# A change to a kernel

A Trainium2 kernel in raw Bass. Each change is traced through the code before it is run; then its result is given, and at the end why.

## The inputs

From the reference program:

~~~python
D_MODEL = 1024
BATCH = 1
SEQ = 2048
DEPTH = 1
DEC_BATCH = 8
DEC_SEQ = 1
PAST_LEN = 16384
PAGE_SIZE = 128
HEAD_DIM = 128
RET_HEADS = 4
RET_W = RET_HEADS * HEAD_DIM
MLA_HEADS = 4
MLA_NOPE = 128
MLA_ROPE = 64
MLA_V = 128
MLA_W = MLA_HEADS * MLA_V
Q_LORA = 384
KV_LORA = 256
MEM_HEADS = 4
MEM_W = MEM_HEADS * HEAD_DIM
N_MEM = 256
D_MIX = RET_W + MLA_W + MEM_W
RET_CHUNK = 128
Q_BLOCK = 128
ROPE_BASE = 10000.0
EPS = 1e-6
MLA_SCALE = (MLA_NOPE + MLA_ROPE) ** -0.5
MEM_SCALE = HEAD_DIM ** -0.5
IN_SIZES = (RET_W, RET_W, RET_W, Q_LORA, KV_LORA, MLA_ROPE, MEM_W, D_MIX)
D_IN = RET_W * 3 + Q_LORA + KV_LORA + MLA_ROPE + MEM_W + D_MIX
kernel_name = 'hybrid_retention_mla_memory_step'
_drawn_inputs = setup_inputs
def setup_inputs(seed: int = 0) -> dict:
    key = jax.random.key(seed)
    ks = jax.random.split(key, 24)
    f32 = jnp.float32
    N_PAGES = PAST_LEN // PAGE_SIZE
    n_used = DEC_BATCH * N_PAGES
    N_PHYS = n_used + n_used // 4
    nrm = lambda k, shape, scale: jax.random.normal(k, shape, f32) * scale
    gain = lambda k, shape: 1.0 + 0.02 * jax.random.normal(k, shape, f32)
    perm = jax.random.permutation(ks[6], N_PHYS)
    page_table = perm[:n_used].reshape(DEC_BATCH, N_PAGES).astype(jnp.int32)
    return {
        'x_prompt': nrm(ks[0], (BATCH, SEQ, D_MODEL), 1.0),
        'x_sample': nrm(ks[1], (DEC_BATCH, DEC_SEQ, D_MODEL), 1.0),
        'mem_prompt': nrm(ks[2], (BATCH, N_MEM, D_MODEL), 1.0),
        'cache_ckv': nrm(ks[3], (DEPTH, N_PHYS, PAGE_SIZE, KV_LORA), 1.0),
        'cache_kpe': nrm(ks[4], (DEPTH, N_PHYS, PAGE_SIZE, MLA_ROPE), 1.0),
        'page_table': page_table,
        'state_ret': nrm(ks[5], (DEPTH, DEC_BATCH, RET_HEADS, HEAD_DIM, HEAD_DIM), 0.1),
        'cache_mem_k': nrm(ks[7], (DEPTH, DEC_BATCH, N_MEM, MEM_HEADS, HEAD_DIM), 1.0),
        'cache_mem_v': nrm(ks[8], (DEPTH, DEC_BATCH, N_MEM, MEM_HEADS, HEAD_DIM), 1.0),
        'norm_g': gain(ks[9], (DEPTH, D_MODEL)),
        'w_in': nrm(ks[10], (DEPTH, D_MODEL, D_IN), D_MODEL ** -0.5),
        'ret_gn_g': gain(ks[11], (DEPTH, RET_W)),
        'mla_qnorm_g': gain(ks[12], (DEPTH, Q_LORA)),
        'w_uq': nrm(ks[13], (DEPTH, Q_LORA, MLA_HEADS, MLA_NOPE + MLA_ROPE), Q_LORA ** -0.5),
        'w_uk': nrm(ks[14], (DEPTH, KV_LORA, MLA_HEADS, MLA_NOPE), KV_LORA ** -0.5),
        'mla_kvnorm_g': gain(ks[15], (DEPTH, KV_LORA)),
        'w_uv': nrm(ks[16], (DEPTH, KV_LORA, MLA_HEADS, MLA_V), KV_LORA ** -0.5),
        'mem_norm_g': gain(ks[17], (DEPTH, D_MODEL)),
        'w_mem_kv': nrm(ks[18], (DEPTH, D_MODEL, 2 * MEM_W), D_MODEL ** -0.5),
        'w_out': nrm(ks[19], (DEPTH, D_MIX, D_MODEL), D_MIX ** -0.5),
        'final_norm_g': gain(ks[20], (D_MODEL,)),
    }
def setup_inputs(seed=0):
    import zlib
    import numpy as np
    out = dict(_drawn_inputs(seed))
    spreads = {}
    factors = {'cache_ckv': 8.0,
     'cache_kpe': 8.0,
     'ret_gn_g': 71.991,
     'mla_qnorm_g': 8.0,
     'mla_kvnorm_g': 8.994,
     'mem_norm_g': 23.714,
     'final_norm_g': 25.174,
     'cache_mem_k': 7.934,
     'cache_mem_v': 6.682}
    for name, (base, spread) in spreads.items():
        noise = np.random.default_rng([zlib.crc32(name.encode()), seed]).standard_normal(out[name].shape)
        drawn = base * np.exp(spread * noise) if base else spread * noise
        out[name] = __import__('jax').numpy.asarray(drawn.astype(out[name].dtype))
    for name, factor in factors.items():
        out[name] = (out[name] * factor).astype(out[name].dtype)
    return out
~~~

## The kernel

This version passes the check below. Parts that the changes do not touch are left out, as marked.

~~~python
from contextlib import ExitStack
import numpy as np
import concourse.bass as bass
from concourse import mybir
F32 = mybir.dt.float32
F32R = mybir.dt.float32r
I32 = mybir.dt.int32
ALU = mybir.AluOpType
ACT = mybir.ActivationFunctionType
AX_X = mybir.AxisListType.X
RMAX = bass.bass_isa.ReduceOp.max
P = 128
D = 1024
# ... lines 14 to 20 left out
QL = 384
KVL = 256
NMEM = 256
MIX = 3 * HEADS * HD
W3 = HEADS * HD
# ... lines 26 to 29 left out
BLOCKS = SEQ // P
# ... lines 31 to 40 left out
class Room:
    def __init__(self, nc, ctx, tag):
        self.nc, self.ctx, self.tag, self.sems = nc, ctx, tag, []
        ctx.callback(self.clear)
    def sb(self, name, shape, dt=F32):
        return self.ctx.enter_context(self.nc.sbuf_tensor(f"{self.tag}_{name}", shape, dt))
    def ps(self, name, shape, dt=F32):
        return self.ctx.enter_context(self.nc.psum_tensor(f"{self.tag}_{name}", shape, dt))
    def sem(self, name):
        self.sems.append(self.nc.alloc_semaphore(f"{self.tag}_{name}"))
        return self.sems[-1]
# ... lines 52 to 108 left out
def project(nc, t):
    with ExitStack() as ctx:
# ... lines 111 to 121 left out
        kv = stage[:, :, :, :].rearrange("p b x n -> p b (x n)")
        with ExitStack() as early:
            def first(name, shape, dt=F32):
                return early.enter_context(nc.sbuf_tensor(f"pn_{name}", shape, dt))
# ... lines 126 to 129 left out
            ident = first("ident", [P, P])
# ... lines 131 to 150 left out
        st_out = [r.sem(f"st_out{j}") for j in range(2)]
# ... lines 152 to 163 left out
        with nc.Block() as block:
# ... lines 165 to 271 left out
            def _(act):
# ... lines 273 to 293 left out
                def split(s):
                    w = STRIPES[s][2]
                    act.wait_ge(w_in[s % 2], 16 * (MEM_STRIPES // 2 + s // 2 + 1))
                    if s == 1:
                        act.wait_ge(xn_ok, SAMPLE + 1)
                        act.wait_ge(kT_out, 16)
                    if s >= 2:
                        act.wait_ge(mm_ok, first_tile[s - 1])
                    act.copy(wh[s % 2][:, :, 0:w], raw[:, s % 2, :, 0:w]).then_inc(w_hi, 1)
# ... lines 303 to 349 left out
            def _(dve):
# ... lines 351 to 379 left out
                def split(s):
                    w = STRIPES[s][2]
                    dve.wait_ge(w_hi, s + 1)
                    dve.tensor_tensor(wl[s % 2][:, :, 0:w], raw[:, s % 2, :, 0:w], wh[s % 2][:, :, 0:w], ALU.subtract).then_inc(w_lo, 1)
                def rotate(n):
# ... lines 385 to 395 left out
                    for a in range(2):
                        last = dve.tensor_tensor(by_sin[:, :, a * half:(a + 1) * half], z[:, :, 1 - a, :],
# ... lines 398 to 456 left out
            def _(pe):
                def turn(b):
# ... lines 459 to 477 left out
                def memory_tile(n):
# ... lines 479 to 485 left out
                    mm.then_inc(mm_ok, 1)
                def key_tile(n):
# ... lines 488 to 495 left out
                    mm.then_inc(mm_ok, 1)
                def tile(s, n):
# ... lines 498 to 508 left out
                    mm.then_inc(mm_ok, 1)
                def sample_rows(s, u):
# ... lines 511 to 522 left out
                    if u == rows_at(s)[1]:
                        pe.wait_ge(row4_ok, s + 1)
                        if s >= 1:
                            pe.wait_ge(row_ok, s)
                        pe.matmul(ps_row[:, 0:w], parts[:, :], rows4[:, 0:w], start=True, stop=True).then_inc(row_ps, 1)
                pe.wait_ge(consts, 16)
# ... lines 529 to 539 left out
                pe.wait_ge(w_lo, 1)
                for u in range(BLOCKS):
# ... lines 542 to 545 left out
                    elif u == BLOCKS // 2 + 2:
                        turn(SAMPLE)
                    sample_rows(0, u)
                for s in range(1, len(STRIPES)):
                    pe.wait_ge(w_lo, s + 1)
# ... lines 551 to 555 left out
        self.sem = sem
    def start(self, eng):
        eng.sem_inc(self.sem, 2)
    def of(self, b, ago=0):
        return b + 3 - ago
BATCH4 = 4
BATCHES = BLOCKS // BATCH4
WIDE = BATCH4 * P
STAGES = 7
BANKS = 8
# ... lines 566 to 575 stand in the diff
            if i + 1 < BATCHES and 0 <= m - TURN_AFTER < len(TURNS_OF):
                tiles.append(("turn", i + 1, TURNS_OF[m - TURN_AFTER]))
    act, dve, at = Count(), Count(), Count(-1)
    free, high, low, stage = [], [], [], []
    for what, i, k in tiles:
        if k == "kp":
            high.append(act.up())
            low.append(None)
            free.append(("act", act.at))
            stage.append(None)
        elif what == "turn":
            high.append(act.up())
            low.append(dve.up())
            free.append(("dve", dve.at))
            stage.append(None)
        elif k in ("pe0", "pe1"):
            high.append(None)
            low.append(None)
            free.append(("dve", dve.up()))
            stage.append(None)
        elif k in ("pe0s", "pe1s"):
            free.append(("dve", dve.up()))
            high.append(act.up())
            low.append(dve.up())
            stage.append(at.up())
        else:
            high.append(act.up())
            low.append(dve.up())
            free.append(("dve", dve.at))
            stage.append(at.up())
    return tiles, free, high, low, stage
class Begin:
    def __init__(self, nc, ctx, early):
        def sb(to, name, shape, dt=F32R):
# ... lines 610 to 617 stand in the diff
        zc = r.sb("zc", [P, 2, BATCH4, QL + KVL + ROPE])
# ... lines 619 to 629 stand in the diff
        square = r.sb("square", [P, QL], mybir.dt.bfloat16)
        square_kv = r.sb("square_kv", [P, KVL], mybir.dt.bfloat16)
        total = r.sb("total", [P, 2, 2, BATCH4])
        stat = r.sb("stat", [P, 3, 2, BATCH4])
# ... lines 634 to 637 left out
        k_sin = r.sb("k_sin", [P, BATCH4, ROPE])
        k_parts = r.sb("k_parts", [P, BATCH4, 2, ROPE], F32R)
        xT = r.sb("xT", [P, 2, 2, 5, WIDE], F32R)
        kpT = r.sb("kpT", [P, 2, WIDE], F32R)
# ... lines 642 to 648 stand in the diff
                               "kp_out").split()]
# ... lines 650 to 661 stand in the diff
            return int(k[-1]) + (3 if k[0:3] == "ckv" else 0)
        with nc.Block() as block:
            @block.sync
            def _(sp):
                first = t["s_zn"][0:WIDE, O_CQ:NAT].rearrange("(x p) n -> p x n", p=P)
                sp.dma_start(zc[:, 0, :, QL:], first[:, :, QL:]).then_inc(zk_in, 16)
# ... lines 668 to 674 stand in the diff
                sp.dma_start(raw_q[:, :, :, :].rearrange("p c h d -> p c (h d)"),
                             t["w_uq"].rearrange("a (c p) h d -> p (a c) (h d)", p=P)).then_inc(q_in, 16)
                for g, (what, i, k) in enumerate(tiles):
                    cols = slice(i * WIDE, (i + 1) * WIDE)
                    if k == "kp":
                        sp.wait_ge(act_ok, high[g])
                        sp.dma_start(t["s_kp"][:, cols], kpT[:, i % 2, :].bitcast(F32)).then_inc(kp_out, 16)
# ... lines 682 to 685 left out
                    of = st[:, o % STAGES, :, :].bitcast(F32)
                    sp.wait_ge(dve_ok, low[g])
                    if k[0] == "v":
                        x = i * BATCH4 + int(k[1])
                        to = t["s_v"][:, :, :, x * HD:(x + 1) * HD].rearrange("h p a d -> p a h d")
                        for a in range(2):
                            sp.dma_start(to[:, a, :, :], of[:, a, :].rearrange("p (h d) -> p h d", h=HEADS)).then_inc(st_out[o % STAGES], 16)
                    elif k[0] == "p":
# ... lines 694 to 702 stand in the diff
                    rows = slice(i * WIDE, (i + 1) * WIDE)
                    pool.dma_start(zc[:, i % 2, :, :], t["s_zn"][rows, O_CQ:NAT].rearrange("(x p) n -> p x n", p=P)).then_inc(z_in[i], 16)
                    pool.dma_start(rot[:, i % 2, :, :], t["c_rot"][rows, 2 * HD:].rearrange("(x p) n -> p x n", p=P)).then_inc(z_in[i], 16)
                def load_turned(i):
                    if i >= 2:
                        pool.wait_ge(dve_ok, free[index["prod", i - 2, "pe1s"]][1])
                    pool.dma_start(rotT[:, i % 2, :, :], t["c_rotT"][:, :, i * WIDE:(i + 1) * WIDE]).then_inc(rot_in[i % 2], 16)
                pool.wait_ge(k_in, 16)
# ... lines 711 to 713 left out
                for i in range(BATCHES):
                    pool.wait_ge(normed, i + 1)
                    rows = slice(i * WIDE, (i + 1) * WIDE)
# ... lines 717 to 720 left out
                    if i + 2 < BATCHES:
                        load(i + 2)
                        load_turned(i + 2)
                    if i == 2:
                        for k in ("k0", "q0", "pe0s"):
                            o = stage[index["prod", 0, k]]
                            pool.wait_ge(st_out[o % STAGES], landed(o))
                        pool.wait_ge(kp_out, 16)
                        pool.dma_start(begin.keys[:, :, :], t["s_k"][0, :, :, 0:WIDE]).then_inc(begin.arrived, 16)
                        pool.dma_start(begin.query[:, :, :], t["s_qn"][0, :, :, 0:WIDE]).then_inc(begin.arrived, 16)
                        for half in range(2):
# ... lines 732 to 737 stand in the diff
            @block.scalar
            def _(act):
                def squares(i, n):
                    act.wait_ge(z_in[i], 32 if i else 16)
                    if i >= 2:
                        act.wait_ge(normed, i - 1)
                    x, w = (slice(0, QL), QL) if n < BATCH4 else (slice(QL, QL + KVL), KVL)
                    act.wait_ge(sq_ok, squared(i) + n)
                    act.activation(square[:, 0:w], zc[:, i % 2, n % BATCH4, x], ACT.Square,
                                   accum_out=total[:, i % 2, n // BATCH4, n % BATCH4:n % BATCH4 + 1]).then_inc(sq_ok, 1)
                def high_part(g):
# ... lines 749 to 751 left out
                    if stage[g] is not None and stage[g] >= STAGES:
                        act.wait_ge(st_out[stage[g] % STAGES], landed(stage[g] - STAGES))
                    if k in ("pe0s", "pe1s"):
                        act.wait_ge(r_ok, 2 * i + int(k[2]) + 1)
                        act.copy(st[:, stage[g] % STAGES, 0, :], turned[:, :]).then_inc(act_ok, 1)
                        return
                    act.wait_ge(mm_ok, g + 1)
                    if k == "kp":
                        if i >= 2:
                            act.wait_ge(kp_out, 16 * (i - 1))
                        act.copy(kpT[:, i % 2, :], ps[:, g % BANKS, :]).then_inc(act_ok, 1)
                    elif what == "turn":
                        if i >= 2:
                            act.wait_ge(mm_ok, index["prod", i - 2, "pe1s"] + 1)
                        act.copy(xT[:, i % 2, 0, part(k), :], ps[:, g % BANKS, :]).then_inc(act_ok, 1)
                    else:
                        act.copy(st[:, stage[g] % STAGES, 0, :], ps[:, g % BANKS, :]).then_inc(act_ok, 1)
# ... lines 769 to 775 stand in the diff
                    high_part(g)
                    if what == "prod" and i + 1 < BATCHES and k in ("k0", "k1"):
                        for n in range(BATCH4):
                            squares(i + 1, BATCH4 * int(k[1]) + n)
                    if i == 0 and k == "cq2":
                        act.wait_ge(q_in, 16)
                        act.copy(w_n[:, 0, :, :, :], raw_q[:, :, :, 0:HD]).then_inc(w_hi, 1)
                    if what == "prod" and i == 0 and k == "v1":
                        act.copy(w_p[:, 0, 0, :, :, :], raw_q[:, :, :, HD:])
                        for n, here, there in halves:
                            last = act.copy(w_p[:, 0, 1, :, :, here], raw_q[:, :, :, HD + there.start:HD + there.stop])
                        last.then_inc(w_hi, 1)
            @block.vector
            def _(dve):
                link = linker(dve, chain)
                def root(i):
                    dve.wait_ge(sq_ok, squared(i + 1))
# ... lines 793 to 797 left out
                def first_root(a):
                    if a == 0:
                        dve.wait_ge(sq_ok, squared(1))
                    link(dve.tensor_scalar(stat[:, 0, a, :], total[:, 0, a, :], 1.0 / (KVL if a else QL), EPS, ALU.mult, ALU.add))
                    inverse_root(dve, link, stat[:, 0, a, :], stat[:, 1, a, :], stat[:, 2, a, :])
                def norm(i, n):
                    j = i % 2
                    if n == 0:
                        if i >= 1:
                            dve.wait_ge(mm_ok, index["turn", i - 1, "cq2"] + 1)
                        if i >= 2:
                            dve.wait_ge(new_out[j], 32 * (i // 2))
                        dve.wait_ge(gk_in, 16)
                        for x in range(BATCH4):
                            last = dve.scalar_tensor_tensor(ckvn[:, j, x, :], zc[:, j, x, QL:QL + KVL], stat[:, 1, 1, x:x + 1],
                                                            gains[:, QL:], ALU.mult, ALU.mult)
                        last.then_inc(ckv_ok, 1)
                    elif n == 1:
                        kp, half = zc[:, j, :, QL + KVL:], ROPE // 2
                        dve.wait_ge(rot0_in, 16)
# ... lines 818 to 822 left out
                        dve.tensor_tensor(k_parts[:, :, 1, :], kpe[:, j, :, :], k_parts[:, :, 0, :], ALU.subtract).then_inc(kp_ok, 1)
                    else:
                        dve.wait_ge(gq_in, 16)
                        for x in range((n - 2) * 2, (n - 1) * 2):
                            last = dve.scalar_tensor_tensor(cqn[:, x, :], zc[:, j, x, 0:QL], stat[:, 1, 0, x:x + 1], gains[:, 0:QL],
                                                            ALU.mult, ALU.mult)
                        if n == 3:
                            last.then_inc(normed, 1)
# ... lines 831 to 837 stand in the diff
                        dve.tensor_tensor(w_n[:, 1, :, :, :], raw_q[:, :, :, 0:HD], w_n[:, 0, :, :, :], ALU.subtract).then_inc(w_lo, 1)
                    else:
                        dve.tensor_tensor(w_p[:, 1, 0, :, :, :], raw_q[:, :, :, HD:], w_p[:, 0, 0, :, :, :], ALU.subtract)
                        for _, here, there in halves:
                            last = dve.tensor_tensor(w_p[:, 1, 1, :, :, here], raw_q[:, :, :, HD + there.start:HD + there.stop],
                                                     w_p[:, 0, 1, :, :, here], ALU.subtract)
                        last.then_inc(w_lo, 1)
                def low_part(g):
# ... lines 846 to 849 left out
                    if k in ("pe0", "pe1"):
                        dve.wait_ge(mm_ok, g + 1)
                        dve.wait_ge(rot_in[i % 2], 16 * (i // 2 + 1))
                        dve.tensor_tensor(by_cos[:, :], bank, rotT[:, i % 2, 0, :], ALU.mult).then_inc(dve_ok, 1)
                        return
                    if k in ("pe0s", "pe1s"):
                        dve.wait_ge(mm_ok, g + 1)
                        dve.tensor_tensor(by_sin[:, :], bank, rotT[:, i % 2, 1, :], ALU.mult).then_inc(dve_ok, 1)
                        dve.wait_ge(dve_ok, free[g][1])
                        dve.tensor_tensor(turned[:, :], by_cos[:, :], by_sin[:, :], ALU.add).then_inc(r_ok, 1)
                        dve.wait_ge(act_ok, high[g])
                        o = stage[g] % STAGES
                        dve.tensor_tensor(st[:, o, 1, :], turned[:, :], st[:, o, 0, :], ALU.subtract).then_inc(dve_ok, 1)
                        return
                    dve.wait_ge(act_ok, high[g])
                    if what == "turn":
                        dve.tensor_tensor(xT[:, i % 2, 1, part(k), :], bank, xT[:, i % 2, 0, part(k), :], ALU.subtract).then_inc(dve_ok, 1)
                    else:
                        o = stage[g] % STAGES
                        dve.tensor_tensor(st[:, o, 1, :], bank, st[:, o, 0, :], ALU.subtract).then_inc(dve_ok, 1)
                dve.wait_ge(zk_in, 16)
                for x in range(BATCH4):
                    kv = zc[:, 0, x, QL:QL + KVL]
# ... lines 873 to 891 left out
            def _(pe):
                THREE = ((0, 0), (1, 0), (0, 1))
                def turn(g):
                    _, i, k = tiles[g]
                    if k == "ckv0":
                        pe.wait_ge(ident_in, 16)
                        pe.wait_ge(ckv_ok, i + 1)
                    if k == "kp":
                        pe.wait_ge(kp_ok, i + 1)
                    if k == "cq0":
                        pe.wait_ge(normed, i + 1)
                    for x in range(BATCH4):
# ... lines 904 to 909 left out
                        mm = pe.transpose(ps[:, g % BANKS, x * P:(x + 1) * P], of, ident[:, :])
                    mm.then_inc(mm_ok, 1)
                def product(g):
                    _, i, k = tiles[g]
                    j = i % 2
                    if k == "k0":
                        pe.wait_ge(dve_ok, low[index["turn", i, "ckv1"]])
# ... lines 917 to 924 stand in the diff
                    out = ps[:, g % BANKS, :]
                    n = int(k[2 if k[0] == "p" else 1])
                    head = slice(n * P, (n + 1) * P)
                    chunks = range(2) if k[0] in "kv" else range(3)
                    steps = [(c, a, b) for c in chunks for a, b in THREE]
                    for c, a, b in steps:
                        first, last = (c, a, b) == steps[0], (c, a, b) == steps[-1]
                        if k[0] == "k":
                            mm = pe.matmul(out, w_k[:, a, c, head], xT[:, j, b, 3 + c, :], start=first, stop=last)
# ... lines 934 to 940 left out
                    mm.then_inc(mm_ok, 1)
                for g, (what, i, k) in enumerate(tiles):
                    if g >= BANKS:
                        who, count = free[g - BANKS]
                        pe.wait_ge(act_ok if who == "act" else dve_ok, count)
# ... lines 946 to 955 left out
class Ahead:
    def __init__(self, nc, ctx):
        def sb(name, shape, dt=F32R):
            return ctx.enter_context(nc.sbuf_tensor(f"ahead_{name}", shape, dt))
        self.raw = [sb(f"raw{c}", [P, 2, D], F32) for c in range(3)]
        self.wh, self.wl = [sb(n, [P, 2, D]) for n in ("wh", "wl")]
        self.cat, self.gate = [sb(n, [P, JC, P], F32) for n in ("cat", "gate")]
        self.ch, self.cl = [sb(n, [P, JC, P]) for n in ("ch", "cl")]
        self.w_in = [nc.alloc_semaphore(f"ahead_w_in{c}") for c in range(3)]
        self.gate_in, self.cat_in, self.w_hi, self.w_ok, self.silu_ok, self.gated_ok, self.hi_ok, self.lo_ok = [
            nc.alloc_semaphore(f"ahead_{n}") for n in "gate_in cat_in w_hi w_ok silu_ok gated_ok hi_ok lo_ok".split()]
        self.sems = self.w_in + [self.gate_in, self.cat_in, self.w_hi, self.w_ok, self.silu_ok, self.gated_ok, self.hi_ok, self.lo_ok]
JC = MIX // P
AHEAD_COLS = 5 * 2 * D + 4 * MIX
# ... lines 970 to 976 stand in the diff
                              for n, of in (("keys", begin.keys), ("query", begin.query), ("q_rot", begin.q_rot))]
        value = [[of_head("value", 0, j) for j in range(BATCHES)]]
        early.close()
        ahead = Ahead(nc, last)
        assert AHEAD_COLS == 4 * 2 * SEQ
        for name, of in (("keys", keys), ("query", query), ("q_rot", q_rot), ("value", value)):
# ... lines 983 to 989 stand in the diff
        ph = r.sb("ph", [P, RING, 2 * PAIR], F32R)
        pl = r.sb("pl", [P, RING, 2 * PAIR], F32R)
        cat = r.sb("cat", [P, 2, PAIR])
# ... lines 993 to 1000 stand in the diff
        cat_out = [r.sem(f"cat_out{j}") for j in range(2)]
        units = [(h, p) for h in range(HEADS) for p in range(PAIRS_Q)]
        def chunks(u, q):
# ... lines 1004 to 1006 left out
        for u in range(len(units)):
            mid = first_chunk[u][0] + len(chunks(u, 0))
            first_chunk[u][1] = mid
            first_chunk.append([mid + len(chunks(u, 1)), 0])
            first_group.append(first_group[-1] + units[u][1] + 1)
        steps = [(u, g) for u, (_, p) in enumerate(units) for g in range(0, p + 1, 2)]
# ... lines 1013 to 1018 left out
        def with_ends(items, nexts):
            for n, (what, u, (q, c)) in enumerate(items):
# ... lines 1021 to 1026 left out
        def order():
# ... lines 1028 to 1031 left out
            yield ("turn",) + steps[0]
            for k, (u, g) in enumerate(steps):
# ... lines 1034 to 1038 left out
                if k + 1 < len(steps):
                    yield ("turn",) + steps[k + 1]
# ... lines 1041 to 1044 left out
                    yield ("cat", u, 0)
        LAST = (HEADS - 1) * PAIRS_Q
        w_rows = t["w_out"].rearrange("a (j p) n -> p (a j) n", p=P)
        gate0 = ahead.gate[:, :, :]
# ... lines 1049 to 1055 stand in the diff
                                 cat[:, u % 2, :].rearrange("p (x q) -> p x q", x=2)).then_inc(cat_out[u % 2], 16)
                    if u == LAST:
                        sp.wait_ge(pv_ps, first_group[LAST])
                        for c in range(3):
                            sp.dma_start(ahead.raw[c][:, :, :], w_rows[:, 2 * c:2 * c + 2, :]).then_inc(ahead.w_in[c], 16)
                        sp.dma_start(gate0, t["s_zt"][W3:, 0:P].rearrange("(j p) q -> p j q", p=P)).then_inc(ahead.gate_in, 16)
                    if u == LAST + 1:
                        sp.wait_ge(cat_out[LAST % 2], 16 * (LAST // 2 + 1))
                        sp.dma_start(ahead.cat[:, :, :].rearrange("p j q -> p (j q)"), t["s_cat"][0, :, :]).then_inc(ahead.cat_in, 16)
# ... lines 1065 to 1067 left out
            def _(pool):
                for h in range(HEADS):
                    b = h % 2
                    if h >= 2:
                        pool.wait_ge(pv_ps, first_group[(h - 1) * PAIRS_Q])
# ... lines 1073 to 1078 stand in the diff
                            for half in range(2):
                                pool.dma_start(q_rot[b][j][half * ROPE:(half + 1) * ROPE, :, :],
                                               t["s_qp"][h * ROPE:(h + 1) * ROPE, :, cols]).then_inc(sem, 16)
                        if h == 0 and j >= 1:
                            pool.dma_start(kpT[j][:, :], t["s_kp"][:, cols]).then_inc(kp_in[j], 16)
                        pool.dma_start(value[b][j][:, :, :], t["s_v"][h, :, :, cols]).then_inc(v_in[b][j], 16)
            @block.vector
            def _(dve):
                link = linker(dve, chain)
                def score(u, q, n):
                    s, at = u % ROWS, first_chunk[u][q]
                    if u >= ROWS and (q, n) == (0, 0):
                        dve.wait_ge(pT_ps, first_group[u - ROWS + 1])
                    c, w = chunks(u, q)[n]
                    dve.wait_ge(s_ps, at + n + 1)
                    m = causal[:, 8 * P - w * P:] if n == len(chunks(u, q)) - 1 else causal[:, 0:w * P]
                    dve.tensor_tensor_reduce(out=row[:, s, q, c * P:(c + w) * P], in0=ps_s[:, (at + n) % 3, 0:w * P],
                                             in1=m, scale=1.0, scalar=-3.0e38, op0=ALU.add, op1=ALU.max,
                                             accum_out=chunk_max[:, s, q, n:n + 1]).then_inc(s_ok, 1)
                def bias(u, q):
                    s, n = u % ROWS, len(chunks(u, q))
                    dve.wait_ge(s_ok, first_chunk[u][q] + n)
                    link(dve.reduce_max(soft[:, s, q, 0:1], chunk_max[:, s, q, 0:n], AX_X))
                    dve.tensor_scalar(soft[:, s, q, 1:2], soft[:, s, q, 0:1], -MLA_SCALE, None, ALU.mult).then_inc(bias_ok, 1)
                def normalise(u, q):
                    s = u % ROWS
                    n = (2 * units[u][1] + q + 1) * P
                    dve.wait_ge(exp_ok, 2 * u + q + 1)
                    link(dve.reciprocal(soft[:, s, q, 3:4], soft[:, s, q, 2:3]))
                    dve.tensor_scalar(row[:, s, q, 0:n], row[:, s, q, 0:n], soft[:, s, q, 3:4], None, ALU.mult).then_inc(row_ok, 1)
                def low_part(u, g):
                    n = first_group[u] + g
# ... lines 1111 to 1117 stand in the diff
                    elif what == "exp":
                        bias(u, n)
                    elif what == "norm":
                        normalise(u, n)
                        if (u, n) == (len(units) - 4, 1):
                            dve.wait_ge(ahead.w_hi, 1)
                            dve.tensor_tensor(ahead.wl[:, :, :], ahead.raw[0][:, :, :], ahead.wh[:, :, :], ALU.subtract)\
                               .then_inc(ahead.w_ok, 1)
                        elif (u, n) == (len(units) - 1, 1):
                            dve.wait_ge(ahead.cat_in, 16)
                            dve.wait_ge(ahead.silu_ok, 1)
                            dve.tensor_tensor(ahead.cat[:, :, :], ahead.cat[:, :, :], gate0, ALU.mult).then_inc(ahead.gated_ok, 1)
                    elif what == "turn":
                        for g in groups(u, n):
                            low_part(u, g)
                        if (u, n) == (len(units) - 1, 4):
                            dve.wait_ge(ahead.hi_ok, 1)
                            dve.wait_ge(ahead.gated_ok, 1)
                            dve.tensor_tensor(ahead.cl[:, :, :], ahead.cat[:, :, :], ahead.ch[:, :, :], ALU.subtract)\
                               .then_inc(ahead.lo_ok, 1)
            @block.scalar
            def _(act):
                def exp(u, q):
                    s = u % ROWS
                    n = (2 * units[u][1] + q + 1) * P
                    act.wait_ge(bias_ok, 2 * u + q + 1)
                    act.activation(row[:, s, q, 0:n], row[:, s, q, 0:n], ACT.Exp, bias=soft[:, s, q, 1:2], scale=MLA_SCALE,
                                   accum_out=soft[:, s, q, 2:3]).then_inc(exp_ok, 1)
                def high_part(u, g):
                    n = first_group[u] + g
                    w = width(u, g)
                    act.wait_ge(pT_ps, n + 1)
                    if n >= RING:
                        act.wait_ge(pv_ps, n - RING + 1)
                    act.copy(ph[:, n % RING, 0:w], ps_p[:, n % RING, 0:w]).then_inc(ph_ok, 1)
                for what, u, n in order():
                    if what == "exp":
                        exp(u, n)
                        if (u, n) == (len(units) - 1, 1):
                            act.wait_ge(ahead.gate_in, 16)
                            act.activation(gate0, gate0, ACT.Silu).then_inc(ahead.silu_ok, 1)
                    elif what == "turn":
                        for g in groups(u, n):
                            high_part(u, g)
                        if (u, n) == (len(units) - 5, 2):
                            act.wait_ge(ahead.w_in[0], 16)
                            act.copy(ahead.wh[:, :, :], ahead.raw[0][:, :, :]).then_inc(ahead.w_hi, 1)
                        elif (u, n) == (len(units) - 1, 2):
                            act.wait_ge(ahead.gated_ok, 1)
                            act.copy(ahead.ch[:, :, :], ahead.cat[:, :, :]).then_inc(ahead.hi_ok, 1)
                    elif what == "cat":
                        act.wait_ge(pv_ps, first_group[u + 1])
                        if u >= 2:
                            act.wait_ge(cat_out[u % 2], 16 * (u // 2))
                        act.copy(cat[:, u % 2, :], ps_o[:, 0:PAIR]).then_inc(cat_ok, 1)
            @block.tensor
            def _(pe):
                arrived = set()
                def score(u, q, n):
                    h, p = units[u]
                    b = h % 2
                    for j in range(p // 2 + 1):
# ... lines 1180 to 1186 stand in the diff
                                    pe.wait_ge(kp_in[j], 16)
                    x = 2 * p + q
                    block = slice(x % BATCH4 * P, (x % BATCH4 + 1) * P)
                    xq, xr = query[b][x // BATCH4], q_rot[b][x // BATCH4]
                    c, w = chunks(u, q)[n]
                    at = first_chunk[u][q] + n
                    if at >= 3:
                        pe.wait_ge(s_ok, at - 2)
# ... lines 1195 to 1200 left out
                    pe.matmul(out, xr[:, 1, block], xp[:, of], start=False, stop=True).then_inc(s_ps, 1)
                def turn(u, g):
                    h, p = units[u]
                    n = first_group[u] + g
                    if g == 0:
                        pe.wait_ge(row_ok, 2 * u + 2)
                    if n >= RING:
                        pe.wait_ge(pl_ok, n - RING + 1)
# ... lines 1209 to 1214 left out
                    mm.then_inc(pT_ps, 1)
                def values(u, g):
# ... lines 1217 to 1219 left out
                    if g == 0 and u >= 1:
                        pe.wait_ge(cat_ok, u)
                    if ("v", h, g // 2) not in arrived:
                        arrived.add(("v", h, g // 2))
                        pe.wait_ge(v_in[b][g // 2], 16 * (h // 2 + 1))
                    pe.wait_ge(pl_ok, n + 1)
# ... lines 1226 to 1235 left out
                    mm.then_inc(pv_ps, 1)
                for what, u, n in order():
                    if what == "score":
                        score(u, *n)
                    elif what == "turn":
                        for g in groups(u, n):
                            turn(u, g)
                    elif what == "values":
# ... lines 1244 to 1250 stand in the diff
        wh = r.sb("wh", [P, JC - 2, D], F32R)
        wl = r.sb("wl", [P, JC - 2, D], F32R)
        wraw = r.sb("wraw", [P, 2, 2, D])
        gain = r.sb("gain", [P, D])
        parts = r.sb("parts", [P, 2, DEC])
        cat = [ahead.cat, r.sb("cat1", [P, JC, P])]
        gate = [ahead.gate, r.sb("gate1", [P, JC, P])]
        silu = r.sb("silu", [P, JC, P])
# ... lines 1259 to 1265 stand in the diff
        s_stat = r.sb("s_stat", [DEC, 4])
        ps = r.ps("ps", [P, 2, D])
        ps_g = r.ps("ps_g", [P, JC, DEC])
        ps_s = r.ps("ps_s", [P, 512])
        ps_f = r.ps("ps_f", [DEC, D])
        (consts, w_ok, chain, s_in, s_gate_ps, s_silu_ok, s_gated_ok, s_clear, s_mm, s_rows_ok, s_ps, s_chain, s_y_ok,
         s_out) = [r.sem(n) for n in ("consts w_ok chain s_in s_gate_ps s_silu_ok s_gated_ok s_clear s_mm s_rows_ok s_ps "
                                      "s_chain s_y_ok s_out").split()]
        w_in = ahead.w_in + [r.sem(f"w_in{c}") for c in range(3, JC // 2)]
# ... lines 1275 to 1277 left out
        w_hi = r.sem("w_hi")
        silu_ok, gated_ok, hi_ok, lo_ok, y_ps, h_ok, y_ok = [
            Mark(r.sem(n)) for n in "silu_ok gated_ok hi_ok lo_ok y_ps h_ok y_ok".split()]
        flat = "p j q -> p (j q)"
        y, x = ahead.raw[1], ahead.raw[2]
        raw = [ahead.raw[0][:, :, :], y[:, :, :], x[:, :, :], wraw[:, 0, :, :], wraw[:, 1, :, :], ahead.raw[0][:, :, :]]
# ... lines 1284 to 1289 left out
        with nc.Block() as block:
            @block.sync
            def _(sp):
# ... lines 1293 to 1311 left out
                sp.dma_start(parts[:, :, :].rearrange("p n b -> p (n b)"), t["c_parts"][:, 0:2 * DEC]).then_inc(consts, 16)
                sp.dma_start(gain[:, :], t["final_norm_g"].unsqueeze(0).to_broadcast([P, D])).then_inc(consts, 16)
                sp.wait_ge(s_gate_ps, 1)
                load(1, 0, 1)
                sp.wait_ge(ahead.w_ok, 1)
# ... lines 1317 to 1324 left out
                sp.dma_start(s_x, t["x_sample"].rearrange("b s d -> (b s) d")).then_inc(consts, 16)
# ... lines 1326 to 1429 left out
            def _(pe):
# ... lines 1431 to 1447 left out
                def body(b, i, j, first=False):
                    pe.wait_ge(lo_ok.sem, lo_ok.of(b))
                    pe.wait_ge(h_ok.sem, h_ok.of(b, 2))
                    for c in range(JC):
# ... lines 1452 to 1457 left out
                        high, low = (ahead.wh[:, c, :], ahead.wl[:, c, :]) if c < 2 else (wh[:, c - 2, :], wl[:, c - 2, :])
# ... lines 1459 to 1481 left out
QUADS = 4
# ... lines 1483 to 1498 left out
def sample_attention_and_retention(nc, t, keep):
    with ExitStack() as ctx:
        r = Room(nc, ctx, "sa")
        index, q32, ident, pull, low = keep.index, keep.q32, keep.ident, keep.pull, keep.low
# ... lines 1503 to 1549 left out
        normed = m.sb("normed", [P, HEADS, HD])
# ... lines 1551 to 1574 left out
        with nc.Block() as block:
# ... lines 1576 to 1629 left out
            def _(dve):
# ... lines 1631 to 1634 left out
                def turn(g, n):
# ... lines 1636 to 1682 left out
                def new_state(b):
                    dve.wait_ge(out_ps, b + 1)
                    dve.wait_ge(st_ps, b + 1)
                    for h in range(HEADS):
                        last = dve.scalar_tensor_tensor(state[:, h, :], state[:, h, :], S_DEC[h], bank_b[:, h, :], ALU.mult, ALU.add)
# ... lines 1688 to 1985 left out
class Keep:
    def __init__(self, nc, ctx):
        def sb(name, shape, dt=F32):
            return ctx.enter_context(nc.sbuf_tensor(f"keep_{name}", shape, dt))
        self.index = sb("index", [P, STEPS], I32)
        self.q32 = sb("q32", [P, SETS, 3 * QUADS, QR])
        self.ident = sb("ident", [P, P])
        self.pull = sb("pull", [P, QUADS, QUADS * ROWS_Q])
        self.low = sb("low", [P, 2, SETS])
# ... lines 1995 to 1997 left out
def sample_prepare(nc, t, keep):
    with ExitStack() as ctx:
        r = Room(nc, ctx, "sp")
        index, q32, ident, low0 = keep.index, keep.q32, keep.ident, keep.low[:, 0, :]
# ... lines 2002 to 2008 left out
        w_uk = r.sb("w_uk", [P, 2, HEADS, HD])
# ... lines 2010 to 2049 left out
        q_in = r.sb("q_in", [P, 3, QUADS, HEADS * DEC])
# ... lines 2051 to 2066 left out
        with nc.Block() as block:
# ... lines 2068 to 2128 left out
            def _(dve):
                link = linker(dve, chain)
                def rotate(x, h, d, c, s, out_view):
                    half = d // 2
                    for a in range(2):
                        lo, hi = slice(a * half, (a + 1) * half), slice((1 - a) * half, (2 - a) * half)
                        dve.tensor_tensor(cos[:, 0:h, lo], x[:, :, lo], c[:, lo].unsqueeze(1).to_broadcast([DEC, h, half]), ALU.mult)
                        last = dve.tensor_tensor(sin[:, 0:h, lo], x[:, :, hi], s[:, lo].unsqueeze(1).to_broadcast([DEC, h, half]),
# ... lines 2137 to 2139 left out
                def new_state(b):
                    dve.wait_ge(outer_ps, b + 1)
                    for h in range(HEADS):
                        last = dve.scalar_tensor_tensor(state[:, b, h, :], state[:, b, h, :], G[h],
# ... lines 2144 to 2187 left out
                for s in range(3):
                    last = dve.tensor_tensor(prod[:, s, :, :], q4[:, s, :, :],
# ... lines 2190 to 2414 left out
def shape_tables():
# ... lines 2416 to 2425 left out
    causal = np.zeros((P, 8 * P), f)
# ... lines 2427 to 2429 left out
    row, col = i[:, None, None, None], np.arange(ROWS_Q)[None, None, None, :]
# ... lines 2431 to 2456 left out
OUTPUTS = (("y_prompt", (1, SEQ, D)), ("y_sample", (DEC, 1, D)), ("new_ckv_p", (1, 1, SEQ, KVL)),
# ... lines 2458 to 2465 left out
def build(nc, arrays):
    t = {name: nc.dram_tensor(name, shape, dt, kind="ExternalInput").ap() for name, (shape, dt) in arrays.items()}
    t.update((name, nc.dram_tensor(name, shape, F32, kind="ExternalOutput").ap()) for name, shape in OUTPUTS)
    t.update((name, nc.dram_tensor(name, shape, F32, kind="Internal").ap()) for name, shape in SCRATCH + PARTS)
    project(nc, t)
    with ExitStack() as ctx:
        keep = Keep(nc, ctx)
        sample_prepare(nc, t, keep)
        sample_attention_and_retention(nc, t, keep)
    with ExitStack() as ctx, ExitStack() as last, ExitStack() as early:
# ... lines 2476 to 2482 stand in the diff
    nc = bacc.Bacc("TRN2", target_bir_lowering=False, num_devices=1)
    arrays = {name: np.ascontiguousarray(inputs[name]) for name in INPUTS}
    arrays.update(shape_tables())
# ... lines 2486 to 2488 left out
~~~

## The check

Each version is built for the chip and then run in the instruction-level simulator with its race detector on. The run must end, and the outputs must be finite and agree with the reference within bounds. A version can fail by a data race, a semaphore race, a deadlock, NaN or inf, wrong values, a read of memory that it has not written, or a refusal by the build. The simulator fills memory that was never written with NaN and refuses most reads of bytes that still belong to an earlier tile.

## Change 1, to the kernel above

~~~diff
--- before.py
+++ after.py
@@ -566,10 +566,11 @@
 TURNS_OF = ("ckv0", "ckv1", "kp", "cq0", "cq1", "cq2")
 PRODUCTS = tuple(f"{k}{n}" for k in "kvq" for n in range(HEADS)) + ("pe0", "pe0s", "pe1", "pe1s")
 TURN_AFTER = 10
+LAST_PRODUCTS = [k for k in PRODUCTS if k[0] in "kv"] + [k for k in PRODUCTS if k[0] == "p"] + [k for k in PRODUCTS if k[0] == "q"]
 def prepare_plan():
     tiles = [("turn", 0, k) for k in TURNS_OF[0:2]]
     for i in range(BATCHES):
-        for m, k in enumerate(PRODUCTS):
+        for m, k in enumerate(PRODUCTS if i + 1 < BATCHES else LAST_PRODUCTS):
             tiles.append(("prod", i, k))
             if i == 0 and k == "k3":
                 tiles = tiles + [("turn", 0, k) for k in TURNS_OF[2:]]
@@ -610,8 +611,12 @@
             return to.enter_context(nc.sbuf_tensor(f"begin_{name}", shape, dt))
         self.ident = sb(ctx, "ident", [P, P], F32)
         self.kpT = sb(ctx, "kpT", [P, WIDE])
+        self.causal = sb(ctx, "causal", [P, 8 * P], F32)
         self.keys, self.query, self.q_rot = [sb(early, n, [P, 2, WIDE]) for n in ("keys", "query", "q_rot")]
         self.arrived = nc.alloc_semaphore("begin_arrived")
+        self.st_out = [nc.alloc_semaphore(f"begin_st_out{j}") for j in range(STAGES)]
+        self.landed = []
+        self.sems = [self.arrived] + self.st_out
 def prompt_latent_prepare(nc, t, begin):
     with ExitStack() as ctx:
         r = Room(nc, ctx, "lp")
@@ -619,11 +624,12 @@
         rot = r.sb("rot", [P, 2, BATCH4, 2 * ROPE])
         rotT = r.sb("rotT", [P, 2, 2, WIDE])
         raw_q = r.sb("raw_q", [P, 3, HEADS, HD + ROPE])
-        raw_k = r.sb("raw_k", [P, 2, W3])
+        raw_k = begin.causal[:, :].rearrange("p (c n) -> p c n", c=2)
         raw_v = r.sb("raw_v", [P, 2, W3])
+        w_k = r.sb("w_k", [P, 2, 2, W3], F32R)
+        st = r.sb("st", [P, STAGES, 2, WIDE], F32R)
         w_n = r.sb("w_n", [P, 2, 3, HEADS, HD], F32R)
         w_p = r.sb("w_p", [P, 2, 2, 3, HEADS, ROPE], F32R)
-        w_k = r.sb("w_k", [P, 2, 2, W3], F32R)
         w_v = r.sb("w_v", [P, 2, 2, W3], F32R)
         gains = r.sb("gains", [P, QL + KVL])
         ident = begin.ident
@@ -642,7 +648,6 @@
         by_cos = r.sb("by_cos", [P, WIDE])
         by_sin = r.sb("by_sin", [P, WIDE])
         turned = r.sb("turned", [P, WIDE])
-        st = r.sb("st", [P, STAGES, 2, WIDE], F32R)
         ps = r.ps("ps", [P, BANKS, 512])
         (zk_in, rot0_in, gk_in, gq_in, ident_in, k_in, v_in, q_in, chain, sq_ok, ckv_ok, kp_ok, normed, mm_ok, act_ok, dve_ok, w_hi, w_lo, r_ok, kp_out) = [
             r.sem(n) for n in ("zk_in rot0_in gk_in gq_in ident_in k_in v_in q_in chain sq_ok ckv_ok kp_ok normed mm_ok act_ok dve_ok w_hi w_lo r_ok "
@@ -650,12 +655,13 @@
         z_in = [r.sem(f"z_in{i}") for i in range(BATCHES)]
         rot_in = [r.sem(f"rot_in{j}") for j in range(2)]
         new_out = [r.sem(f"new_out{j}") for j in range(2)]
-        st_out = [r.sem(f"st_out{j}") for j in range(STAGES)]
+        st_out = begin.st_out
         tiles, free, high, low, stage = prepare_plan()
         index = {x: g for g, x in enumerate(tiles)}
         stored = [k for (_, _, k), o in zip(tiles, stage) if o is not None]
         def landed(o):
             return 16 * sum(2 if stored[n][0] == "v" else 1 for n in range(o % STAGES, o + 1, STAGES))
+        begin.landed = [landed(max(o for o in range(len(stored)) if o % STAGES == j)) for j in range(STAGES)]
         def squared(i):
             return max(2 * BATCH4 * i - BATCH4, 0)
         def part(k):
@@ -668,7 +674,7 @@
                 sp.dma_start(gains[:, QL:], t["mla_kvnorm_g"].to_broadcast([P, KVL])).then_inc(gk_in, 16)
                 sp.dma_start(ident[:, :], t["c_ident"]).then_inc(ident_in, 16)
                 sp.dma_start(zc[:, 0, :, 0:QL], first[:, :, 0:QL]).then_inc(z_in[0], 16)
-                sp.dma_start(raw_k[:, :, :], t["w_uk"].rearrange("a (c p) h d -> p (a c) (h d)", p=P)).then_inc(k_in, 16)
+                sp.dma_start(raw_k, t["w_uk"].rearrange("a (c p) h d -> p (a c) (h d)", p=P)).then_inc(k_in, 16)
                 sp.dma_start(gains[:, 0:QL], t["mla_qnorm_g"].to_broadcast([P, QL])).then_inc(gq_in, 16)
                 sp.dma_start(rot[:, 0, :, :], t["c_rot"][0:WIDE, 2 * HD:].rearrange("(x p) n -> p x n", p=P)).then_inc(rot0_in, 16)
                 sp.dma_start(raw_v[:, :, :], t["w_uv"].rearrange("a (c p) h d -> p (a c) (h d)", p=P)).then_inc(v_in, 16)
@@ -694,9 +700,6 @@
                         sp.dma_start(t["s_qp"][int(k[2]) * P:(int(k[2]) + 1) * P, :, cols], of).then_inc(st_out[o % STAGES], 16)
                     else:
                         sp.dma_start(t["s_k" if k[0] == "k" else "s_qn"][int(k[1]), :, :, cols], of).then_inc(st_out[o % STAGES], 16)
-                for o in range(len(stored) - STAGES, len(stored)):
-                    sp.wait_ge(st_out[o % STAGES], landed(o))
-                sp.wait_ge(kp_out, 16 * BATCHES)
             @block.gpsimd
             def _(pool):
                 def load(i):
@@ -732,6 +735,8 @@
                             pool.dma_start(begin.q_rot[half * ROPE:(half + 1) * ROPE, :, :], t["s_qp"][0:ROPE, :, 0:WIDE])\
                                 .then_inc(begin.arrived, 16)
                         pool.dma_start(begin.kpT[:, :], t["s_kp"][:, 0:WIDE]).then_inc(begin.arrived, 16)
+                        pool.wait_ge(w_lo, 1)
+                        pool.dma_start(begin.causal[:, :], t["c_causal"]).then_inc(begin.arrived, 16)
                 for j in range(2):
                     pool.wait_ge(new_out[j], 32 * BATCHES // 2)
             halves = ((0, slice(0, ROPE // 2), slice(ROPE // 2, ROPE)), (1, slice(ROPE // 2, ROPE), slice(0, ROPE // 2)))
@@ -769,7 +774,7 @@
                 for n in range(BATCH4):
                     squares(0, n)
                 act.wait_ge(k_in, 16)
-                act.copy(w_k[:, 0, :, :], raw_k[:, :, :]).then_inc(w_hi, 1)
+                act.copy(w_k[:, 0, :, :], raw_k).then_inc(w_hi, 1)
                 act.wait_ge(v_in, 16)
                 act.copy(w_v[:, 0, :, :], raw_v[:, :, :]).then_inc(w_hi, 1)
                 for g, (what, i, k) in enumerate(tiles):
@@ -831,7 +836,7 @@
                 def weights(n):
                     dve.wait_ge(w_hi, n + 1)
                     if n == 0:
-                        dve.tensor_tensor(w_k[:, 1, :, :], raw_k[:, :, :], w_k[:, 0, :, :], ALU.subtract).then_inc(w_lo, 1)
+                        dve.tensor_tensor(w_k[:, 1, :, :], raw_k, w_k[:, 0, :, :], ALU.subtract).then_inc(w_lo, 1)
                     elif n == 1:
                         dve.tensor_tensor(w_v[:, 1, :, :], raw_v[:, :, :], w_v[:, 0, :, :], ALU.subtract).then_inc(w_lo, 1)
                     elif n == 2:
@@ -917,8 +922,9 @@
                         pe.wait_ge(w_lo, 1)
                     if k == "v0":
                         pe.wait_ge(w_lo, 2)
+                    if k in ("q0", "pe0"):
+                        pe.wait_ge(dve_ok, low[index["turn", i, "cq2"]])
                     if k == "q0":
-                        pe.wait_ge(dve_ok, low[index["turn", i, "cq2"]])
                         pe.wait_ge(w_lo, 3)
                     if k == "pe0":
                         pe.wait_ge(w_lo, 4)
@@ -970,7 +976,7 @@
 def prompt_latent_attention(nc, t, begin, early, last):
     with ExitStack() as ctx:
         r = Room(nc, ctx, "la")
-        r.sems.append(begin.arrived)
+        r.sems.extend(begin.sems)
         def of_head(name, b, j):
             return (early if b == 0 else ctx).enter_context(nc.sbuf_tensor(f"la_{name}{b}_{j}", [P, 2, WIDE], F32R))
         keys, query, q_rot = [[[of if j == 0 else of_head(n, 0, j) for j in range(BATCHES)]]
@@ -983,7 +989,7 @@
             of.append([of_head(name, 1, j) for j in range(BATCHES)])
         kpT = [begin.kpT] + [r.sb(f"kpT{j}", [P, WIDE], F32R) for j in range(1, BATCHES)]
         ident = begin.ident
-        causal = r.sb("causal", [P, 8 * P])
+        causal = begin.causal
         row = r.sb("row", [P, ROWS, 2, SEQ])
         chunk_max = r.sb("chunk_max", [P, ROWS, 2, CHUNK])
         soft = r.sb("soft", [P, ROWS, 2, 4])
@@ -993,8 +999,8 @@
         ps_s = r.ps("ps_s", [P, 3, 512])
         ps_p = r.ps("ps_p", [P, RING, 512])
         ps_o = r.ps("ps_o", [P, 512])
-        consts, chain, s_ps, s_ok, bias_ok, exp_ok, row_ok, pT_ps, ph_ok, pl_ok, pv_ps, cat_ok = [r.sem(n) for n in (
-            "consts chain s_ps s_ok bias_ok exp_ok row_ok pT_ps ph_ok pl_ok pv_ps cat_ok").split()]
+        chain, s_ps, s_ok, bias_ok, exp_ok, row_ok, pT_ps, ph_ok, pl_ok, pv_ps, cat_ok = [r.sem(n) for n in (
+            "chain s_ps s_ok bias_ok exp_ok row_ok pT_ps ph_ok pl_ok pv_ps cat_ok").split()]
         kp_in = [r.sem(f"kp_in{j}") for j in range(BATCHES)]
         in_ = [[r.sem(f"in{b}_{j}") for j in range(BATCHES)] for b in range(2)]
         v_in = [[r.sem(f"v_in{b}_{j}") for j in range(BATCHES)] for b in range(2)]
@@ -1049,7 +1055,6 @@
         with nc.Block() as block:
             @block.sync
             def _(sp):
-                sp.dma_start(causal[:, :], t["c_causal"]).then_inc(consts, 16)
                 for u, (h, p) in enumerate(units):
                     sp.wait_ge(cat_ok, u + 1)
                     sp.dma_start(t["s_cat"][2 * p:2 * p + 2, :, W3 + h * P:W3 + (h + 1) * P].rearrange("x p q -> p x q"),
@@ -1073,6 +1078,9 @@
                     for j in range(BATCHES):
                         cols = slice(j * WIDE, (j + 1) * WIDE)
                         sem = in_[b][j]
+                        if (h, j) == (0, BATCHES - 1):
+                            for o in range(STAGES):
+                                pool.wait_ge(begin.st_out[o], begin.landed[o])
                         if (h, j) != (0, 0):
                             pool.dma_start(keys[b][j][:, :, :], t["s_k"][h, :, :, cols]).then_inc(sem, 16)
                             pool.dma_start(query[b][j][:, :, :], t["s_qn"][h, :, :, cols]).then_inc(sem, 16)
@@ -1111,7 +1119,7 @@
                     w = width(u, g)
                     dve.wait_ge(ph_ok, n + 1)
                     dve.tensor_tensor(pl[:, n % RING, 0:w], ps_p[:, n % RING, 0:w], ph[:, n % RING, 0:w], ALU.subtract).then_inc(pl_ok, 1)
-                dve.wait_ge(consts, 16)
+                dve.wait_ge(begin.arrived, 96)
                 for what, u, n in order():
                     if what == "score":
                         score(u, *n)
@@ -1180,7 +1188,7 @@
                         if (h, j) not in arrived:
                             arrived.add((h, j))
                             if (h, j) == (0, 0):
-                                pe.wait_ge(begin.arrived, 80)
+                                pe.wait_ge(begin.arrived, 96)
                             else:
                                 pe.wait_ge(in_[b][j], 64 * (h // 2 + ((b, j) != (0, 0))))
                                 if h == 0:
@@ -1244,7 +1252,7 @@
                         for g in groups(u, n):
                             values(u, g)
     return ahead
-def merge(nc, t, ahead, ident):
+def merge(nc, t, ahead, ident, h):
     with ExitStack() as ctx:
         r = Room(nc, ctx, "mg")
         r.sems.extend(ahead.sems)
@@ -1259,7 +1267,6 @@
         gated = r.sb("gated", [P, JC, P])
         ch = [ahead.ch, r.sb("ch1", [P, JC, P], F32R)]
         cl = [ahead.cl, r.sb("cl1", [P, JC, P], F32R)]
-        h = r.sb("h", [P, D])
         stat = r.sb("stat", [P, 4])
         s_cat = r.sb("s_cat", [P, JC, DEC])
         s_silu = r.sb("s_silu", [P, JC, DEC])
@@ -2476,7 +2483,7 @@
         begin = Begin(nc, ctx, early)
         prompt_latent_prepare(nc, t, begin)
         ahead = prompt_latent_attention(nc, t, begin, early, last)
-        merge(nc, t, ahead, begin.ident)
+        merge(nc, t, ahead, begin.ident, begin.causal)
 def kernel(**inputs):
     import concourse.bacc as bacc
     from concourse.bass_utils import run_bass_kernel_spmd
~~~

### Trace

1. Hunks in order.
- `LAST_PRODUCTS`: batch 3 runs k, v, pe, q; shifts `index`, `stage`, banks.
- `Begin`: new `causal` [P, 1024] F32; `st_out` semaphores now owned by `begin`.
- `raw_k` becomes a view of `begin.causal`; `w_k` and `st` are allocated earlier in room "lp".
- `begin.landed`: final count per stage slot.
- SP load, ACT copy and DVE subtract use the `raw_k` view.
- Removed SP tail: waits on the last seven `st_out` and on `kp_out`.
- Pool at `i == 2`: `wait_ge(w_lo, 1)`, mask load into `begin.causal`, +16 on `arrived`.
- PE: `pe0` also waits for the cq2 low part.
- Attention: clears `begin.sems`, drops `consts`, waits `arrived` 96, pool waits `begin.landed` before (h, j) = (0, 3).
- `merge`: `h` is `begin.causal`.

2. Plan counts. Each batch stages 4 k + 4 v + 4 q + pe0s + pe1s = 14 tiles; 56 in all, o = 0..55. 14 is a multiple of 7, so batch 3 starts at slot 0. Batch 3: k0..k3 o = 42..45, v0..v3 46..49 (slots 4, 5, 6, 0), pe0s 50, pe1s 51, q0..q3 52..55 (slots 3..6). `begin.landed` takes o = 49..55. `landed` reads `stored`, so it follows the new order. Slot 0: batches 0 to 2 give k0 (1) + v3 (2) = 3 each, batch 3 the same, total 12 × 16 = 192, matching SP's DMAs. No turn tiles are inserted in batch 3 (`i + 1 < BATCHES`).

3. Does the reorder break a wait? In batch 3 pe0 precedes q0, and the new `k in ("q0", "pe0")` wait on `low[index["turn", 3, "cq2"]]` covers its `xT` read; that tile lies in batch 2's tail, so the count is reached. `r_ok` waits `2 * i + int(k[2]) + 1` = 7, 8, pe0s before pe1s as before. References to `index["prod", i - 2, "pe1s"]` reach only batches 0 and 1, where pe1s is still last.

4. `raw_k` as mask buffer. Shape [P, 2, 512] = [P, 2, W3]. Writer: SP DMA, `k_in`. Readers: ACT copy (`w_hi` 1), then DVE subtract after `w_hi >= 1`, raising `w_lo` to 1. Can the mask overwrite a live `raw_k`? `pool.wait_ge(w_lo, 1)` follows both reads; the four `w_lo` increments are all DVE's, in order n = 0..3. Closed. `w_lo` does not depend on Pool's batch 2 work, so no cycle.

5. `arrived`: keys, query, 2 × q_rot, kpT, causal = 6 × 16 = 96. Both waits use the full 96. DVE's first `score` reads `causal` after it.

6. Removed `kp_out` wait. ACT waits `kp_out >= 16 * (i - 1)`: at most 32, at i = 3; Pool waits 16. The kp stores of batches 2 and 3 (to 48, 64) are now waited for by no printed line. `kp_out` is an `r.sem` of "lp", cleared by `Room.clear` at exit, and attention's Pool reads `s_kp` columns for j = 1, 2, 3. Can a store still be in flight? kp tile 3 is the third turn in batch 2's tail; SP issues it before the stores of o = 40..55. The Trainium skill, "DMA: Bandwidth & Descriptors", states that completion is not FIFO per issuing engine in general, but that each engine's semaphore write is strongly ordered behind that engine's earlier writes. All these stores have 128 partitions, so all 16 engines take part. ACT's waits `landed(o - 7)` for o = 52..55 cover o = 45..48, issued after both kp stores. On the chip the kp data has then landed. No wait names `kp_out` 48 or 64, though, so in semaphore terms the increments are unordered with the clear, and the `s_kp` reads for j = 2, 3 have no direct edge. `Room.clear` and the block-exit behaviour are left out.

7. Stores left open at the end of prepare: o = 49..55, that is v3, pe0s, pe1s, q0..q3 of batch 3, reading `st` slots 0..6 and writing within columns 1536..2047 of `s_v`, `s_qp`, `s_qn`. DRAM readers: h = 0, j = 0..2 read columns below 1536, stored by o ≤ 41, covered by ACT's waits up to o = 48. At (0, 3) Pool waits all seven final counts, and every later load follows in Pool's program. The DRAM side of `st_out` is closed; the clear at the end of attention follows those waits.

8. SBUF side: `st` is freed while those DMAs may still read it. Who writes its bytes next? Offsets from the end of `begin.q_rot`, per partition, taking allocation as stacked in printed order: zc 2·4·704·4 = 22528; rot 4096; rotT 8192; raw_q 9216; raw_v 4096; w_k 8192; sum 56320 (55 KiB). `st` spans 55 to 83 KiB, slot s at 55 + 4s KiB.
Attention, same base: keys j = 1..3 at 0 to 12 KiB, query 12 to 24, q_rot 24 to 36, value 0..3 36 to 52. All early head-0 loads stay under 55 KiB. `early.close()` frees these plus `begin`'s 12 KiB, and `Ahead` (16384 words = 64 KiB) covers −12 to 52. Head-1 tiles follow: keys[1] 52 to 68, query[1] 68 to 84. These overlay `st`, and Pool loads them at h = 1, after the `begin.landed` waits. `kpT[1..3]`, `row`, `ph`, `pl`, `cat` start at 116 KiB, beyond `st`. The move of `st` thus places it under tiles written only after the waits. Closed, under the stacked layout.

9. The other DMA source, lp `kpT`. From 83 KiB: w_n 12, w_p 12, w_v 8, gains 2.5, squares 1.25 give about 119 KiB; the left-out tiles (ckvn 8, cqn 6, kpe 2 by their indexing, and k_cos 1), k_sin 1, k_parts 2, xT 40 put `kpT` near 179 to 183 KiB. Attention: kpT 116 to 122, `row` ROWS × 16 KiB. ROWS is left out; with 3, `row` ends at 170 and `ph`, `pl`, `cat` run on to about 188, with 4 `row` itself covers 178. Either way ACT or DVE writes these bytes early in attention, with no wait on `kp_out` 48 or 64. This is a write after an unwaited DMA read, a second exposure of step 6.

10. `merge`: `h` [P, D] = [P, 1024] F32 matches `causal`; last mask read is DVE's in the previous block. Space: `causal` replaces `raw_k`, attention's `causal` and `h`; no growth in these phases.

11. Weighing. `st_out`, `arrived`, the reorder and the aliasing close on printed lines. The kp stores of batches 2 and 3 lost their only wait: ordering rests on same-queue strong ordering, not on a semaphore edge. First met is the clear of `kp_out` at exit of "lp"; then the `s_kp` read at j = 2 and the overwrite of lp `kpT`. Whether the clear is reported depends on left-out code; the increments have in practice arrived by then. Forecast: the unguarded increment against the clear is the likeliest first report, a data race next, a pass quite possible.

Verdict before the run: it fails with a semaphore race (chance of passing: 42 in 100).

### Result

The version passed the check. It also gave the right result on a Trainium2 chip.

## Why change 1 passed

A near version failed with a data race:

~~~text
RaceCondition: Single-core race (core 0)
WRITE(la_chunk_max) without proper synchronization with prior op READ(lp_st) that updates begin_st_out2 to 128, but this WRITE only waited on begin_st_out2 >= 112 since its last clear or decrement (99 increments before that are not counted). The prior op is SDMA packets on HWDGE queue of SP (qSPDynamicHW) engines 0,1,2,3,4,5,6,7,8,9,10,11,12,13,14,15 (#378 on engine 0).
[cut]
~~~

From that version to this one (the hunks that bear on the fault; 2 others are left out):

~~~diff
--- before.py
+++ after.py
@@ -628,7 +627,8 @@
         raw_k = begin.causal[:, :].rearrange("p (c n) -> p c n", c=2)
         raw_v = r.sb("raw_v", [P, 2, W3])
+        w_k = r.sb("w_k", [P, 2, 2, W3], F32R)
+        st = r.sb("st", [P, STAGES, 2, WIDE], F32R)
         w_n = r.sb("w_n", [P, 2, 3, HEADS, HD], F32R)
         w_p = r.sb("w_p", [P, 2, 2, 3, HEADS, ROPE], F32R)
-        w_k = r.sb("w_k", [P, 2, 2, W3], F32R)
         w_v = r.sb("w_v", [P, 2, 2, W3], F32R)
         gains = r.sb("gains", [P, QL + KVL])
@@ -649,12 +649,12 @@
         by_sin = r.sb("by_sin", [P, WIDE])
         turned = r.sb("turned", [P, WIDE])
-        st = r.sb("st", [P, STAGES, 2, WIDE], F32R)
         ps = r.ps("ps", [P, BANKS, 512])
-        (zk_in, rot0_in, gk_in, gq_in, ident_in, k_in, v_in, q_in, chain, sq_ok, ckv_ok, kp_ok, normed, mm_ok, act_ok, dve_ok, w_hi, w_lo, r_ok) = [
-            r.sem(n) for n in ("zk_in rot0_in gk_in gq_in ident_in k_in v_in q_in chain sq_ok ckv_ok kp_ok normed mm_ok act_ok dve_ok w_hi w_lo r_ok").split()]
+        (zk_in, rot0_in, gk_in, gq_in, ident_in, k_in, v_in, q_in, chain, sq_ok, ckv_ok, kp_ok, normed, mm_ok, act_ok, dve_ok, w_hi, w_lo, r_ok, kp_out) = [
+            r.sem(n) for n in ("zk_in rot0_in gk_in gq_in ident_in k_in v_in q_in chain sq_ok ckv_ok kp_ok normed mm_ok act_ok dve_ok w_hi w_lo r_ok "
+                               "kp_out").split()]
         z_in = [r.sem(f"z_in{i}") for i in range(BATCHES)]
         rot_in = [r.sem(f"rot_in{j}") for j in range(2)]
         new_out = [r.sem(f"new_out{j}") for j in range(2)]
-        st_out, kp_out = begin.st_out, begin.kp_out
+        st_out = begin.st_out
         tiles, free, high, low, stage = prepare_plan()
         index = {x: g for g, x in enumerate(tiles)}
~~~

The change drops SP's tail waits, so seven stores (o = 49..55) may still be reading `st` when room "lp" is freed. The rule comes from the code: bytes under `st` are safe to write after `pool.wait_ge(begin.st_out[o], begin.landed[o])`.

Allocating `st` right after `w_k` achieves this. With stacked allocation it spans 55 to 83 KiB past `begin.q_rot`, under head-1 `keys` and `query` (52 to 84 KiB). Pool loads those at h = 1, after that wait.

In the near version `st` came after `turned`, and the message puts `la_chunk_max` over it. Slot 2 takes k2 and q1 in batches 0 to 2, then k2 (112) and pe1s (128) in batch 3. ACT's wait before refilling the slot gives 112, and DVE's `score` writes `chunk_max` with nothing covering 128. The earlier kernel also had `st` last, and the SP tail waits protected it.

The kp stores of batches 2 and 3 have no wait of their own. The Trainium skill, "DMA: Bandwidth & Descriptors", states that a semaphore increment lands only after every earlier write from that SDMA engine. SP issues both kp stores before o = 40. These 128-partition stores use all 16 engines, and ACT waits in full for stores up to o = 48. On the chip that orders the kp data and the `kp_out` increments. Within each ring the later stores' writes also come after the kp stores' reads of `kpT`.

The trace in hindsight. Step 6 found the ordering and then set it aside: "No wait names `kp_out` 48 or 64, though, so in semaphore terms the increments are unordered with the clear". It assumed that only a wait on the same semaphore counts as order. A `kp_out` increment is itself an earlier write from each SDMA engine. On the chip the rule quoted in that step therefore puts it, with the `s_kp` data, before the `st_out` increments met by `act.wait_ge(st_out[stage[g] % STAGES], landed(stage[g] - STAGES))`.

Step 9, "a write after an unwaited DMA read", fails because a later packet's write in the same ring comes after the kp store's read of `kpT`, and ACT waits for such later stores in full. Step 11 ranked this non-fault first, and the run reported neither a semaphore race nor a data race.

The counts in steps 2, 5, 7 and 8 hold on recount. Step 8 closed the real risk, the placement of `st`, so a pass followed from the trace's own steps.

To carry over. When a change removes the final waits on stores out of a tile that is then freed, add up the offsets to find the next tile on those bytes and the wait before its first write. The read of a store with no wait of its own is still ordered if a DMA issued later from the same queue, on all the same SDMA engines, is waited for in full.
